# A change to a kernel

A Trainium2 kernel in raw Bass for eight cores. Each change is traced through the code before it is run; then its result is given, and at the end why.

## The inputs

From the reference program:

~~~python
D_MODEL = 1024
BATCH = 4
SEQ = 4096
DEPTH = 1
PLE_DIM = 256
HEAD_DIM = 64
DILATED_CFG = ((128, 1), (512, 4), (2048, 16))
N_GROUPS = 3
HEADS_PER_GROUP = 8
ATT_HEADS = N_GROUPS * HEADS_PER_GROUP
ATT_QKV = ATT_HEADS * HEAD_DIM
ATT_OUT = HEADS_PER_GROUP * HEAD_DIM
ROT_DIM = HEAD_DIM // 4
ROPE_THETA = 500000.0
GLA_HEADS = 4
GLA_DK = 128
GLA_DV = 256
GLA_KEY = GLA_HEADS * GLA_DK
GLA_VAL = GLA_HEADS * GLA_DV
GLA_GATE_RANK = 16
GLA_TAU = 16.0
GLA_CHUNK = 64
EPS = 1e-6
IN_SPLITS = (ATT_QKV, ATT_QKV, ATT_QKV, ATT_OUT,
             GLA_KEY, GLA_KEY, GLA_VAL, GLA_GATE_RANK, GLA_VAL,
             D_MODEL, D_MODEL)
IN_COLS = sum(IN_SPLITS)
def setup_inputs(seed: int = 0) -> dict:
    key = jax.random.key(seed)
    ks = jax.random.split(key, 18)
    f32 = jnp.float32
    def nrm(k, shape, fan_in):
        return jax.random.normal(k, shape, f32) * (fan_in ** -0.5)
    def gain(k, shape):
        return 1.0 + 0.1 * jax.random.normal(k, shape, f32)
    return {
        "x": jax.random.normal(ks[0], (BATCH, SEQ, D_MODEL), f32),
        "p": jax.random.normal(ks[1], (DEPTH, BATCH, SEQ, PLE_DIM), f32),
        "positions": jnp.broadcast_to(jnp.arange(SEQ, dtype=jnp.int32), (BATCH, SEQ)),
        "norm_g": gain(ks[2], (DEPTH, D_MODEL)),
        "w_in": nrm(ks[3], (DEPTH, D_MODEL, IN_COLS), D_MODEL),
        "qk_norm_q": gain(ks[4], (DEPTH, HEAD_DIM)),
        "qk_norm_k": gain(ks[5], (DEPTH, HEAD_DIM)),
        "gla_gate_w2": nrm(ks[6], (DEPTH, GLA_GATE_RANK, GLA_KEY), GLA_GATE_RANK),
        "gla_gate_b": 0.1 * jax.random.normal(ks[7], (DEPTH, GLA_KEY), f32),
        "gla_norm_g": gain(ks[8], (DEPTH, GLA_DV)),
        "w_att_proj": nrm(ks[9], (DEPTH, ATT_OUT, D_MODEL), ATT_OUT),
        "w_gla_proj": nrm(ks[10], (DEPTH, GLA_VAL, D_MODEL), GLA_VAL),
        "w_out": nrm(ks[11], (DEPTH, D_MODEL, D_MODEL), D_MODEL),
        "ple_norm_g": gain(ks[12], (DEPTH, D_MODEL)),
        "w_ple_gate": nrm(ks[13], (DEPTH, D_MODEL, D_MODEL), D_MODEL),
        "w_ple": nrm(ks[14], (DEPTH, PLE_DIM, D_MODEL), PLE_DIM),
    }
~~~

## The kernel

This version passes the check below. Parts that the changes do not touch are left out, as marked.

~~~python
import numpy as np
import ml_dtypes
import concourse.bass as bass
import concourse.mybir as mybir
from concourse.bass_utils import run_bass_kernel_spmd
F32 = mybir.dt.float32
BF16 = mybir.dt.bfloat16
I32 = mybir.dt.int32
AF = mybir.ActivationFunctionType
ALU = mybir.AluOpType
AX = mybir.AxisListType
NPBF = ml_dtypes.bfloat16
D = 1024
T = 2048
NT = T // 128
# ... lines 16 to 37 left out
        self.d, self.gidx, self.r, self.B, self.halo = d, gidx, r, B, halo
# ... lines 39 to 41 left out
        self.J = B - 16 // d
        self.kt, self.vt, self.qt = tile, tile + 1, tile + 2
        self.prev_halo = False
def _schedule():
    blocks, NB = _blocks()
# ... lines 47 to 49 left out
        for (r, B, halo, bid) in blocks[d]:
# ... lines 51 to 59 left out
GRP, NB = _schedule()
ALLB = [b for g in GRP for b in g]
# ... lines 62 to 64 left out
for _b in ALLB:
    FREED_BY[_b.kt] = ("k_free", _b.n + 1)
    FREED_BY[_b.vt] = ("v_free", _b.n + 1)
# ... lines 68 to 84 stand in the diff
        cols = ((0, C_QA + gi * 512, 512), (512, C_KA + gi * 512, 512), (1024, C_VA + gi * 512, 512))
# ... lines 86 to 91 stand in the diff
    def __init__(self, nc):
# ... lines 93 to 96 left out
        self.banks = [nc.alloc_psum_tensor("bank%d" % i, [128, 512], F32).ap() for i in range(8)]
        self.bankb = [b.bitcast(BF16) for b in self.banks]
# ... lines 99 to 104 left out
        self.pT_d = din("pT", [256, T], F32)
# ... lines 106 to 114 left out
        self.w_in = din("w_in", [D, 10256], F32)
# ... lines 116 to 123 left out
    def alloc(self, name, shape, dt):
        nbytes = int(np.prod(shape[1:])) * (4 if dt in (F32, I32) else 2)
        off = (self.top + 63) // 64 * 64
        self.top = off + nbytes
        assert self.top <= 229344, ("SBUF overflow", self.top)
        self.count += 1
        return self.nc.alloc_sbuf_tensor_at("%s_%d" % (name, self.count), list(shape), dt, offset=off).ap()
    def ring(self, name, n, shape, dt):
        return [self.alloc(name, shape, dt) for _ in range(n)]
    def sbuf(self):
        self.top = 16512
        self.cbf = self.alloc("cbf", [128, 13 * 128], BF16)
        self.ident = self.cbf[:, 0:128]
# ... lines 137 to 151 stand in the diff
        XBASE = self.top
        self.wbuf = self.ring("wbuf", 2, [128, 8, 1536], BF16)
        XW = self.top
        self.cosg = self.alloc("cosg", [128, NB, 2, 16], F32)
        self.sing = self.alloc("sing", [128, NB, 2, 16], F32)
        XA = self.top
# ... lines 158 to 164 stand in the diff
        self.top = base
        self.stg1 = self.ring("stg", 3, [128, 512], F32)
        self.xt = self.ring("xt", 6, [128, D], F32)
# ... lines 168 to 179 left out
        self.top = base
        self.stg2 = self.ring("stg", 4, [128, 512], F32)
        self.ost = self.ring("ost", 3, [128, 2, 260], BF16)
# ... lines 183 to 191 left out
        self.qT = self.ring("qT", 4, [128, 4, 128], BF16)
        self.kT = self.ring("kT", 5, [128, 4, 128], BF16)
# ... lines 194 to 197 left out
    def sbuf_gla(self, base):
        self.top = base
        self.ubT = self.alloc("ubT", [128, 8, T], BF16)
# ... lines 201 to 212 left out
        self.lgl = [vb[:, c, 1024:1536] for c in (3, 4, 5)]
# ... lines 214 to 216 left out
        self.ktk = [gb[:, 4 * i:4 * i + 4, 1296:1424] for i in range(2)]
# ... lines 218 to 221 left out
        self.ss3 = self.alloc("ss", [128, 4], F32)
# ... lines 223 to 234 stand in the diff
        self.stg4 = self.ring("stg", 4, [128, 8, 128], F32)
# ... lines 236 to 259 stand in the diff
SIGNALS = (
# ... lines 261 to 263 left out
    "v_one", "k_mm", "v_mm", "q_mm", "k_free", "v_free", "q_free", "sqk", "sqq", "ssq", "lnv", "rs", "rt1", "rt2",
    "gtab", "rot", "tr", "kT", "qT", "scores", "ex", "pv", "pvA_out", "pvB_out", "rl", "uab", "ua_tr", "ua", "w2_cast", "gprod",
    "st_out0", "st_out1", "st_out2", "nat_in0", "nat_in1", "nat_in2",
# ... lines 267 to 275 stand in the diff
    sp = nc.sync
    for dst, src in ((m.cbf, m.cbf_d), (m.trif, m.trif_d), (m.ngT, m.ng_d), (m.pngT, m.png_d), (m.gqb, m.gq_d),
                     (m.gkb, m.gk_d), (m.gqk, m.gqk_d), (m.gnb, m.gn_d), (m.w2aug, m.w2_d)):
        sp.dma_start(out=dst, in_=src).then_inc(s["const_in"], 16)
    sp.dma_start(out=m.posi, in_=m.posb).then_inc(s["pos_in"], 16)
    sp.dma_start(out=m.invt, in_=m.invf).then_inc(s["pos_in"], 16)
# ... lines 282 to 288 left out
        sp.dma_start(out=m.stg3[c % 2], in_=m.w_in[c * 128:(c + 1) * 128, C_VG:C_VG + 1024]).then_inc(
            s["wv_in%d" % (c % 2)], 16)
# ... lines 291 to 293 left out
def sp_norm(nc, m, s):
    sp = nc.sync
# ... lines 296 to 298 left out
        sp.dma_start(out=m.xt[j % 6], in_=m.xs[j * 128:(j + 1) * 128, :]).then_inc(s["x_in%d" % (j % 6)], 16)
    x_load(0)
    x_load(1)
    for j in range(32):
        if j + 2 < 32:
            x_load(j + 2)
        if j < 24:
            if j >= 3:
                sp.wait_ge(s["w1_cast"], j - 2)
            b, o, c0, w, c = FIRST_STEPS[j]
            sp.dma_start(out=m.stg1[j % 3][:, 0:w], in_=m.w_in[c * 128:(c + 1) * 128, c0:c0 + w]).then_inc(
                s["w1_in%d" % (j % 3)], 16)
def sp_attention(nc, m, s):
    sp = nc.sync
# ... lines 313 to 321 stand in the diff
                    sp.wait_ge(s["st_out%d" % k], 16 * len(range(k, 32, 3)))
            if b.J >= 3:
                sp.wait_ge(s["pv"], 4 * (32 + b.J - 3) + 4)
# ... lines 325 to 327 left out
        if c is not None and c.d != 1:
            sp.wait_ge(s["pvA_out"], c.m + 1)
            sp.wait_ge(s["pvB_out"], c.m + 1)
# ... lines 331 to 357 stand in the diff
    for fc in range(1, 8):
        steps += [("fc", fc, p) for p in range(4)]
# ... lines 360 to 365 stand in the diff
def merge_on_dve(step):
    return step[0] == "fc" and FC_PART[step[2]][2]
MERGE_DVE = [sum(1 for x in MERGE_STEPS[:k] if merge_on_dve(x)) for k in range(len(MERGE_STEPS) + 1)]
MERGE_ACT = [k - MERGE_DVE[k] for k in range(len(MERGE_STEPS) + 1)]
# ... lines 370 to 374 left out
def sp_merge(nc, m, s):
    sp = nc.sync
# ... lines 377 to 384 stand in the diff
            else:
                sp.wait_ge(s["m_casta"], MERGE_ACT[k - 3])
        st = m.stg4[k % 4]
        if step[0] == "fc":
            src, nch = srcs[step[2]]
            fc = step[1]
# ... lines 391 to 410 stand in the diff
        sp.dma_start(out=m.xt5[J % 3], in_=m.xs[T + J * 128:T + (J + 1) * 128, :]).then_inc(s["xr_in%d" % (J % 3)], 16)
# ... lines 412 to 430 left out
        pv = m.bankb[j % 4][:, 0:1024].rearrange("p (c t) -> p c t", t=128)
# ... lines 432 to 434 left out
def pe_attention(nc, m, s):
# ... lines 436 to 438 left out
    def project(b, tile, col, done):
        W = m.wbuf[b.gidx % 2][:, :, col:col + 512]
# ... lines 441 to 443 left out
        for c in range(8):
            mm = pe.matmul(m.banks[tile % 3], lhsT=m.hsrc(b.L0, 128, b.d, c), rhs=W[:, c, :], start=(c == 0), stop=(c == 7))
        mm.then_inc(s[done], 1)
    def transposes(b):
        pvw = m.bankb[3].rearrange("p (w c t) -> p w c t", w=2, t=128)
        if b.n >= 1:
# ... lines 450 to 457 stand in the diff
            for c in range(4):
                t = pe.transpose(out=pvw[:, w, c, :], in_=flat[:, c * 128:(c + 1) * 128], identity=m.ident)
        t.then_inc(s["tr"], 1)
    def out_transposes(e):
# ... lines 462 to 468 stand in the diff
            pe.wait_ge(s["ua"], e.J)
        for k in range(4):
            t = pe.transpose(out=pvt[:, k, :], in_=flat[:, k * 128:(k + 1) * 128], identity=m.ident)
        t.then_inc(s["ua_tr"], 1)
    def scores(b, st):
        call = 2 * b.m + st
        msk = m.mask4h if b.prev_halo else m.mask4
        kT, pkT, qT = m.kT[b.n % 5], m.kT[(b.n - 1) % 5], m.qT[b.m % 4]
# ... lines 477 to 495 left out
        J = b.J
# ... lines 497 to 504 left out
    def pv(b, st, which):
        e = 4 * b.m + 2 * st + which
        V, pV, PT = m.V[b.n % 7], m.V[(b.n - 1) % 7], m.PT[e % 4]
        bank = m.banks[6 + st]
# ... lines 509 to 513 left out
        for pi in range(2):
# ... lines 515 to 518 left out
            mm = pe.matmul(reg, lhsT=PT[:, (2 * pi + 1) * 128:(2 * pi + 2) * 128], rhs=V[:, h, :], start=False, stop=True,
# ... lines 520 to 534 stand in the diff
            pv(c, 0, 0)
            pv(c, 0, 1)
# ... lines 537 to 551 stand in the diff
    pe = nc.tensor
    pe.wait_ge(s["w2_cast"], 72)
# ... lines 554 to 573 left out
        pe.matmul(m.banks[5], lhsT=m.glr[j % 3], rhs=m.w2aug, start=True, stop=True).then_inc(s["lgt_ps"], 1)
# ... lines 575 to 607 left out
        for half in range(2):
# ... lines 609 to 615 left out
        tv = m.bankb[3][:, 0:512].rearrange("p (h t) -> p h t", t=128)
# ... lines 617 to 681 left out
    for k, (tg, which, fc) in enumerate(Z_TILES):
        W = m.Wzg if which == "g" else m.Wza
# ... lines 684 to 689 left out
def pe_merge(nc, m, s):
    pe = nc.tensor
    pe.wait_ge(s["z_out"], 48)
    for it in range(32):
# ... lines 694 to 700 left out
        for p, (poff, src, nk, goff) in enumerate(((0, m.uaT, 4, 4), (12, m.ubT, 8, 20))):
# ... lines 702 to 708 left out
            if it >= 2:
                pe.wait_ge(s["sg"], 2 * (it - 2) + p + 1)
# ... lines 711 to 759 stand in the diff
    act.wait_ge(s["const_in"], 144)
    for k, dst in enumerate((m.sinT, m.cosT)):
# ... lines 762 to 769 left out
def act_norm(nc, m, s):
    act = nc.scalar
    def stats(j):
        col = m.ss1[:, j:j + 1]
        act.wait_ge(s["x_in%d" % (j % 6)], 16 * (j // 6 + 1))
        if j >= 1:
            act.wait_ge(s["x_sq"], j)
        act.activation(out=m.junk, in_=m.xt[j % 6], func=AF.Square, accum_out=col).then_inc(s["x_sq"], 1)
        act.wait_ge(s["x_sq"], j + 1)
        act.activation(out=col, in_=col, func=AF.Sqrt, scale=1.0 / D, bias=EPS).then_inc(s["x_root"], 1)
    stats(0)
    stats(1)
    for j in range(32):
        if j + 2 < 32:
            stats(j + 2)
        if j % 2 == 0:
            act.wait_ge(s["x_tr"], j + 1)
            dst = (m.hTh if j < 16 else m.hTo)[:, :, (j % 16) * 128:(j % 16 + 1) * 128]
            pv = m.bankb[j % 4][:, 0:1024].rearrange("p (c t) -> p c t", t=128)
            act.activation(out=dst, in_=pv, func=AF.Copy).then_inc(s["hT_act"], 1)
def act_attention(nc, m, s):
# ... lines 791 to 793 left out
    act.wait_ge(s["w1_cast"], 24)
    act.wait_ge(s["x_sq"], 32)
# ... lines 796 to 802 stand in the diff
        if k >= 2:
            act.wait_ge(s[TILE_DONE[k - 2][0]], TILE_DONE[k - 2][1])
# ... lines 805 to 816 stand in the diff
                act.wait_ge(s["ssq"], a.n + a.m - 1)
            act.activation(out=m.sqs[(a.n + a.m) % 2], in_=m.banks[a.kt % 3], func=AF.Square, scale=0.125).then_inc(
# ... lines 819 to 821 left out
        if a is not None:
# ... lines 823 to 826 left out
            act.activation(out=m.V[a.n % 7][:, :, 0:64], in_=m.banks[a.vt % 3].rearrange("p (h e) -> p h e", e=64),
                           func=AF.Copy).then_inc(s["v_free"], 1)
        if c is not None and c.d != 1:
            act.wait_ge(s["pv"], 4 * c.m + 4)
# ... lines 831 to 858 stand in the diff
            act.activation(out=m.sqs[(a.n + a.m + 1) % 2], in_=m.banks[a.qt % 3], func=AF.Square, scale=0.125).then_inc(
                s["sqq"], 1)
# ... lines 861 to 863 left out
    for which in range(2):
# ... lines 865 to 905 left out
        for half in range(2):
# ... lines 907 to 916 left out
        J = j - 16
# ... lines 918 to 962 left out
def act_merge(nc, m, s):
# ... lines 964 to 966 left out
    def casts(ks):
        for k in ks:
# ... lines 969 to 972 left out
            st = m.stg4[k % 4]
            if step[0] == "fc":
                nch, off, _ = FC_PART[step[2]]
                fc = step[1]
                if fc >= 3:
                    act.wait_ge(s["y_ps"], 8 * (fc - 2))
                act.activation(out=m.wfc[fc % 3][:, off:off + nch, :], in_=st[:, 0:nch, :], func=AF.Copy).then_inc(
# ... lines 980 to 986 stand in the diff
            else:
                act.activation(out=dst, in_=flat, func=AF.Copy).then_inc(s["m_casta"], 1)
# ... lines 989 to 998 left out
def act_final(nc, m, s):
# ... lines 1000 to 1029 stand in the diff
    v.tensor_copy(out=m.posf, in_=m.posi).then_inc(s["posf"], 1)
# ... lines 1031 to 1057 left out
    v.tensor_tensor(out=m.gprod, in0=m.gqk[:, 0:1], in1=m.gqk[:, 1:2], op=ALU.mult).then_inc(s["gprod"], 1)
    v.wait_ge(s["table"], 2)
    for w, gain in enumerate((m.gkb, m.gqb)):
        for half in range(2):
# ... lines 1062 to 1068 left out
def dve_norm(nc, m, s):
    v = nc.vector
    v.wait_ge(s["const_in"], 144)
    def normalise(j):
        col = m.ss1[:, j:j + 1]
        v.wait_ge(s["x_root"], j + 1)
        v.reciprocal(out=col, in_=col).then_inc(s["x_rec"], 1)
        v.wait_ge(s["x_rec"], j + 1)
        if j >= 4:
            v.wait_ge(s["x_tr"], j - 3)
        v.tensor_scalar(out=m.xn[j % 4], in0=m.xt[j % 6], scalar1=col, scalar2=None, op0=ALU.mult).then_inc(s["xn"], 1)
    def cast(k):
        _, o, c0, w, c = FIRST_STEPS[k]
# ... lines 1082 to 1086 left out
    for j in range(32):
# ... lines 1088 to 1091 left out
        if j % 2 == 1:
            v.wait_ge(s["x_tr"], j + 1)
            dst = (m.hTh if j < 16 else m.hTo)[:, :, (j % 16) * 128:(j % 16 + 1) * 128]
            pv = m.bankb[j % 4][:, 0:1024].rearrange("p (c t) -> p c t", t=128)
            v.tensor_copy(out=dst, in_=pv).then_inc(s["hT_dve"], 1)
        if 1 <= j <= 24:
            cast(j - 1)
def dve_attention(nc, m, s):
    v = nc.vector
    v.wait_ge(s["gtab"], 1)
    v.wait_ge(s["x_sq"], 32)
# ... lines 1103 to 1116 stand in the diff
            v.wait_ge(s["rt2"], n - 1)
        if n >= 3:
            v.wait_ge(s["tr"], n - 2)
        v.tensor_tensor(out=m.t16[n % 2][:, w], in0=bank[:, :, 0:16], in1=m.rs[x].to_broadcast([128, 8, 16]), op=ALU.mult)
        v.tensor_tensor(out=m.kqn[n % 3][:, w, :, 16:64], in0=bank[:, :, 16:64], in1=m.rs[x].to_broadcast([128, 8, 48]),
                        op=ALU.mult).then_inc(s[done], 1)
    def rotary(a):
        nw = 1 if a.halo else 2
        t = m.t16[a.n % 2][:, 0:nw]
        swapped = t.rearrange("p w h (a b) -> p w h a b", a=2)[:, :, :, 1::-1, :]
        cb = m.cosg[:, a.n, 0:nw].unsqueeze(2).to_broadcast([128, nw, 8, 16])
        v.wait_ge(s["k_free"], a.n + 1)
        if not a.halo:
            v.wait_ge(s["q_free"], a.m + 1)
        if a.n >= 1:
            v.wait_ge(s["rot"], a.n)
        v.tensor_tensor(out=m.rt1[:, 0:nw], in0=t, in1=cb, op=ALU.mult).then_inc(s["rt1"], 1)
        sb = m.sing[:, a.n, 0:nw].unsqueeze(2).to_broadcast([128, nw, 8, 16])
        v.tensor_tensor(out=m.rt2[:, 0:nw].rearrange("p w h (a b) -> p w h a b", a=2), in0=swapped,
                        in1=sb.rearrange("p w h (a b) -> p w h a b", a=2), op=ALU.mult).then_inc(s["rt2"], 1)
        v.wait_ge(s["rt1"], a.n + 1)
        v.wait_ge(s["rt2"], a.n + 1)
        v.tensor_tensor(out=m.kqn[a.n % 3][:, 0:nw, :, 0:16], in0=m.rt1[:, 0:nw], in1=m.rt2[:, 0:nw], op=ALU.add).then_inc(
            s["rot"], 1)
    def merged(c, st):
        J = c.J
        b4 = m.banks[6 + st][:, 0:260].rearrange("p (h e) -> p h e", e=65)
        v.wait_ge(s["pv"], 4 * c.m + 2 * st + 2)
        if J >= 1:
            v.wait_ge(s["uab"], 2 * J + st - 1)
        v.reciprocal(out=m.rl[st], in_=b4[:, :, 64]).then_inc(s["rl"], 1)
        v.wait_ge(s["rl"], 2 * J + st + 1)
        if J >= 2:
            v.wait_ge(s["ua_tr"], J - 1)
# ... lines 1151 to 1186 stand in the diff
    v.wait_ge(s["v_mm"], NB)
    v.wait_ge(s["pv"], 192)
    v.wait_ge(s["ua"], 16)
# ... lines 1190 to 1226 left out
        v.tensor_copy(out=m.ktk[j % 2], in_=m.bankb[3][:, 0:512].rearrange("p (h t) -> p h t", t=128)).then_inc(s["ktk"], 1)
# ... lines 1228 to 1235 left out
    def chunk_b(j):
        J = j - 16
# ... lines 1238 to 1253 left out
        if J >= 0:
            v.wait_ge(s["ors"], J + 1)
            if J >= 2:
                v.wait_ge(s["ub_ps"], J - 1)
            for h in range(4):
# ... lines 1259 to 1269 stand in the diff
    v = nc.vector
    v.wait_ge(s["ubT"], 16)
    v.wait_ge(s["ub_ps"], 16)
    v.wait_ge(s["kv_ps"], 62)
    v.wait_ge(s["o_ps"], 32)
# ... lines 1275 to 1285 stand in the diff
        v.tensor_tensor(out=dst, in0=dst, in1=m.sz[k % 2], op=ALU.mult).then_inc(s["z_out"], 1)
# ... lines 1287 to 1309 left out
        v.tensor_tensor(out=m.y1[it % 2], in0=B[0], in1=m.sg[0], op=ALU.mult).then_inc(s["y1"], 1)
# ... lines 1311 to 1319 left out
def dve_final(nc, m, s):
    v = nc.vector
    v.wait_ge(s["y_ps"], 64)
# ... lines 1323 to 1366 stand in the diff
    pool.wait_ge(s["x_sq"], 32)
# ... lines 1368 to 1372 left out
    for J in range(NT):
# ... lines 1374 to 1390 left out
    ident = np.eye(128, dtype=np.float32)
# ... lines 1392 to 1403 left out
    blocks, NB = _blocks()
    half = 8
# ... lines 1406 to 1424 left out
    for core in range(8):
# ... lines 1426 to 1452 left out
    for core in range(8):
# ... lines 1454 to 1456 left out
~~~

## The check

Each version is built for the chip and then run in the instruction-level simulator with its race detector on. The run must end, and the outputs must be finite and agree with the reference within bounds. A version can fail by a data race, a semaphore race, a deadlock, NaN or inf, wrong values, a read of memory that it has not written, or a refusal by the build. The simulator fills memory that was never written with NaN and refuses most reads of bytes that still belong to an earlier tile.

## Change 1, to the kernel above

~~~diff
--- before.py
+++ after.py
@@ -68,17 +68,18 @@
     if not _b.halo:
         FREED_BY[_b.qt] = ("q_free", _b.m + 1)
 TILE_DONE = [FREED_BY[_t] for _b in ALLB for _t in ([_b.kt] if _b.halo else [_b.kt, _b.qt])]
-def n_iter(g):
-    return len(GRP[g]) + 3
+GROUP_START = [0, len(GRP[0]), len(GRP[0]) + len(GRP[1]), NB]
 def iterations():
-    for g in range(3):
-        L = GRP[g]
-        for i in range(n_iter(g) + (1 if g == 2 else 0)):
-            a = L[i] if i < len(L) else None
-            b = L[i - 2] if 0 <= i - 2 < len(L) else None
-            c = L[i - 3] if 0 <= i - 3 < len(L) and not L[i - 3].halo else None
-            e = L[i - 4] if 0 <= i - 4 < len(L) and g == 2 and not L[i - 4].halo else None
-            yield g, i, a, b, c, e
+    for i in range(NB + 4):
+        a = ALLB[i] if i < NB else None
+        b = ALLB[i - 2] if 0 <= i - 2 < NB else None
+        c = ALLB[i - 3] if 0 <= i - 3 < NB and not ALLB[i - 3].halo else None
+        e = ALLB[i - 4] if i - 4 >= GROUP_START[2] and not ALLB[i - 4].halo else None
+        yield i, a, b, c, e
+def weight_steps(i):
+    g = 0 if i < GROUP_START[1] else 1 if i < GROUP_START[2] else 2
+    k = i - GROUP_START[g]
+    return range(24 * g + min(2 * k, 24), 24 * g + min(2 * k + 2, 24))
 def group_steps(g):
     if g < 2:
         gi = GROUPS[g + 1][1]
@@ -86,6 +87,7 @@
     else:
         cols = ((0, C_QG, 512), (512, C_KG, 512), (1024, C_GLR, 16))
     return [((g + 1) % 2, o, c0, w, c) for (o, c0, w) in cols for c in range(8)]
+NEXT_STEPS = [x for g in range(3) for x in group_steps(g)]
 FIRST_STEPS = [(0, o, c0, 512, c) for (o, c0) in ((0, C_QA + 1024), (512, C_KA + 1024), (1024, C_VA + 1024))
                for c in range(8)]
 class Memory:
@@ -137,15 +139,21 @@
         self.tri = self.cbf[:, 4 * 128:5 * 128]
         self.mask4 = self.cbf[:, 5 * 128:9 * 128]
         self.mask4h = self.cbf[:, 9 * 128:13 * 128]
-        self.trif = self.alloc("trif", [128, 128], F32)
         self.ngT = self.alloc("ngT", [128, 8], F32)
         self.pngT = self.alloc("pngT", [128, 8], F32)
+        dead = self.top
+        self.trif = self.alloc("trif", [128, 128], F32)
         self.gqb = self.alloc("gqb", [128, 64], F32)
         self.gkb = self.alloc("gkb", [128, 64], F32)
         self.gnb = self.alloc("gnb", [128, 256], F32)
         self.w2aug = self.alloc("w2aug", [32, 512], F32)
         self.gqk = self.alloc("gqk", [128, 2], F32)
         self.gprod = self.alloc("gprod", [128, 1], F32)
+        end = self.top
+        self.top = dead
+        self.pTb = [self.alloc("pTb", [128, T], BF16)]
+        assert self.top <= end
+        self.top = end
         self.hTo = self.alloc("hTo", [128, 8, T], BF16)
         self.hTh = self.alloc("hTh", [128, 8, T], BF16)
         self.uaT = self.alloc("uaT", [128, 4, T], BF16)
@@ -158,7 +166,7 @@
         self.sbuf_norm(XA)
         self.sbuf_attention(XA)
         X3 = self.sbuf_gla(XW)
-        self.sbuf_z(XBASE)
+        self.sbuf_z()
         self.sbuf_merge(XBASE, XW, X3)
         self.sbuf_final(XBASE, X3)
     def sbuf_norm(self, base):
@@ -223,12 +231,12 @@
         self.junk3 = self.alloc("junk", [128, 256], BF16)
         self.ubb = self.ring("ubb", 2, [128, 1024], BF16)
         return X3
-    def sbuf_z(self, base):
-        self.top = base
-        self.stgz = self.ring("stg", 3, [128, 1024], F32)
-        self.Wzg = self.alloc("Wzg", [128, 8, 1024], BF16)
-        self.Wza = self.alloc("Wza", [128, 8, 512], BF16)
-        self.sz = self.ring("sz", 2, [128, 512], F32)
+    def sbuf_z(self):
+        flat = self.hTh.rearrange("p c t -> p (c t)")
+        self.Wzg = flat[:, 0:8192].rearrange("p (c n) -> p c n", c=8)
+        self.Wza = flat[:, 8192:12288].rearrange("p (c n) -> p c n", c=8)
+        stage = flat[:, 12288:16384].bitcast(F32)
+        self.stgz = [stage[:, 0:1024], stage[:, 1024:2048]]
     def sbuf_merge(self, base, limit, X3):
         self.yT = self.hTh
         self.top = base
@@ -236,24 +244,29 @@
         self.wfc = self.ring("wfc", 3, [128, 28, 128], BF16)
         self.sg = self.ring("sg", 2, [128, 512], F32)
         self.y1 = self.ring("yb", 2, [128, 512], F32)
+        self.sz = self.y1
         assert self.top <= limit
         self.top = X3
         self.Wo = self.alloc("Wo", [128, 8, 1024], BF16)
         self.Wpg = self.alloc("Wpg", [128, 8, 1024], BF16)
         self.Wpl = self.alloc("Wpl", [128, 2, 1024], BF16)
+        self.pTb.append(self.alloc("pTb", [128, T], BF16))
     def sbuf_final(self, base, limit):
+        first = self.hTo.rearrange("p c t -> p (c t)").bitcast(F32)
+        second = self.ubT.rearrange("p c t -> p (c t)").bitcast(F32)
+        self.x1 = [(first if J < 8 else second)[:, (J % 8) * 1024:(J % 8 + 1) * 1024] for J in range(NT)]
+        third = self.uaT.rearrange("p c t -> p (c t)")
         self.top = base
-        self.stg5 = self.ring("stg", 3, [128, 1024], F32)
-        self.pTb = self.alloc("pTb", [128, 2, T], BF16)
+        fourth = self.alloc("xnT", [128, 8192], BF16)
+        self.xnT = [(third if J < 8 else fourth)[:, (J % 8) * 1024:(J % 8 + 1) * 1024].rearrange("p (c t) -> p c t", t=128)
+                    for J in range(NT)]
         self.xt5 = self.ring("xr", 3, [128, D], F32)
-        self.x1 = self.ring("xo", 3, [128, D], F32)
-        self.xn5 = self.ring("xm", 3, [128, D], BF16)
-        self.xnT = self.ring("xnT", 2, [128, 8, 128], BF16)
-        self.sg5 = self.ring("sgp", 2, [128, D], F32)
         self.o5 = self.ring("of", 2, [128, D], F32)
+        self.xn5 = self.ring("xm", 2, [128, D], BF16)
         self.junk5 = self.alloc("junk", [128, D], BF16)
         self.ss5 = self.alloc("ss", [128, NT], F32)
-        assert self.top <= limit
+        self.sg5 = self.xt5[0:2]
+        assert self.top <= limit, (self.top, limit)
     def hsrc(self, L0, n, step, c):
         src, s = (self.hTh, L0) if L0 < T else (self.hTo, L0 - T)
         return src[:, c, s:s + (n - 1) * step + 1:step]
@@ -267,9 +280,9 @@
     "wv_in0", "wv_in1", "wv_cast", "s_zero", "glr_ps", "glr", "lgt_ps", "ef", "sp", "lgh", "lgl", "k_ps", "q_ps",
     "cum_ps", "ek", "eq", "v_ps", "vg", "ktT", "qtT", "kt_ps", "ktk", "att_ps", "am", "o_ps", "kv_ps", "stmp", "Sb", "Sf",
     "osq", "oln", "ors", "ubb", "ub_ps", "ubT",
-    "z_in0", "z_in1", "z_in2", "z_cast", "z_ps", "sz", "z_out",
+    "z_in0", "z_in1", "z_cast", "z_ps", "sz", "z_out",
     "m_in0", "m_in1", "m_in2", "m_in3", "m_castd", "m_casta", "y_ps", "sg", "y1", "y2", "yT",
-    "f_in0", "f_in1", "f_in2", "f_cast", "xr_in0", "xr_in1", "xr_in2", "o_mm", "x1", "f_sq", "f_root", "f_rec", "xm",
+    "xr_in0", "xr_in1", "xr_in2", "o_mm", "x1", "f_sq", "f_root", "f_rec", "xm",
     "f_tr", "xnT", "ple_mm", "pg_mm", "sg5", "sg5m", "of", "out_st0", "out_st1",
 )
 def sp_program(nc, m, s):
@@ -313,9 +326,7 @@
     sp.wait_ge(s["xn"], 32)
     sp.wait_ge(s["w1_cast"], 24)
     sp.wait_ge(s["x_tr"], 32)
-    step = 0
-    for g, i, a, b, c, e in iterations():
-        steps = group_steps(g)
+    for i, a, b, c, e in iterations():
         if b is not None and b.d == 1 and not b.halo:
             if b.J == 0:
                 for k in range(3):
@@ -331,27 +342,25 @@
             row0 = (512 * c.J + c.r) if c.d == 4 else c.r
             sp.dma_start(out=m.scr[c.d][row0:row0 + 127 * c.d + 1:c.d, :],
                          in_=m.ost[c.m % 3].rearrange("p b e -> p (b e)")).then_inc(s["st_out%d" % (c.m % 3)], 16)
-        for k in range(2 * i, min(2 * i + 2, len(steps))):
-            _, o, c0, w, cc = steps[k]
+        for step in weight_steps(i):
+            _, o, c0, w, cc = NEXT_STEPS[step]
             if step >= 4:
                 sp.wait_ge(s["w2_cast"], step - 3)
             sp.dma_start(out=m.stg2[step % 4][:, 0:w], in_=m.w_in[cc * 128:(cc + 1) * 128, c0:c0 + w]).then_inc(
                 s["w2_in%d" % (step % 4)], 16)
-            step += 1
 Z_STEPS = [("g", c) for c in range(8)] + [("a", c) for c in range(8)]
 def sp_z(nc, m, s):
     sp = nc.sync
     for k, (which, c) in enumerate(Z_STEPS):
         if k == 0:
-            sp.wait_ge(s["v_ps"], 64)
-            sp.wait_ge(s["ktk"], 32)
-            sp.wait_ge(s["kv_ps"], 62)
-            sp.wait_ge(s["ub_ps"], 16)
-        if k >= 3:
-            sp.wait_ge(s["z_cast"], k - 2)
+            sp.wait_ge(s["v_ps"], 32)
+            sp.wait_ge(s["k_ps"], 16)
+            sp.wait_ge(s["glr_ps"], 17)
+        if k >= 2:
+            sp.wait_ge(s["z_cast"], k - 1)
         c0, w = (C_ZG, 1024) if which == "g" else (C_ZA, 512)
-        sp.dma_start(out=m.stgz[k % 3][:, 0:w], in_=m.w_in[c * 128:(c + 1) * 128, c0:c0 + w]).then_inc(
-            s["z_in%d" % (k % 3)], 16)
+        sp.dma_start(out=m.stgz[k % 2][:, 0:w], in_=m.w_in[c * 128:(c + 1) * 128, c0:c0 + w]).then_inc(
+            s["z_in%d" % (k % 2)], 16)
 def merge_steps():
     later = [("Wo", c) for c in range(8)] + [("Wpg", c) for c in range(8)] + [("Wpl", c) for c in range(2)]
     steps = [("fc", 0, p) for p in range(4)]
@@ -360,6 +369,7 @@
         steps += [("big",) + x for x in later[:3]]
         later = later[3:]
     steps += [("big",) + x for x in later]
+    steps += [("big", "pT", x) for x in range(4)]
     return steps
 MERGE_STEPS = merge_steps()
 FC_PART = ((4, 0, False), (8, 4, True), (8, 12, False), (8, 20, True))
@@ -377,8 +387,11 @@
     srcs = ((m.w_pa, 4), (m.w_in[:, C_GA:C_GA + 1024], 8), (m.w_pb, 8), (m.w_in[:, C_GB:C_GB + 1024], 8))
     for k, step in enumerate(MERGE_STEPS):
         if k == 0:
-            sp.wait_ge(s["z_cast"], 16)
-            sp.wait_ge(s["z_ps"], 48)
+            sp.wait_ge(s["v_ps"], 64)
+            sp.wait_ge(s["ktk"], 32)
+            sp.wait_ge(s["kv_ps"], 62)
+            sp.wait_ge(s["o_ps"], 32)
+            sp.wait_ge(s["lgl"], 32)
         if k >= 4:
             if merge_on_dve(MERGE_STEPS[k - 4]):
                 sp.wait_ge(s["m_castd"], MERGE_DVE[k - 3])
@@ -391,20 +404,21 @@
             sp.dma_start(out=st[:, 0:nch, :],
                          in_=src.rearrange("(c p) n -> p c n", p=128)[:, :, fc * 128:(fc + 1) * 128]).then_inc(
                 s["m_in%d" % (k % 4)], 16)
+        elif step[1] == "pT":
+            c, h = step[2] // 2, step[2] % 2
+            sp.dma_start(out=st.rearrange("p a b -> p (a b)"),
+                         in_=m.pT_d[c * 128:(c + 1) * 128, h * 1024:(h + 1) * 1024]).then_inc(s["m_in%d" % (k % 4)], 16)
         else:
             src = {"Wo": m.w_out, "Wpg": m.w_pg, "Wpl": m.w_ple}[step[1]]
             c = step[2]
             sp.dma_start(out=st.rearrange("p a b -> p (a b)"), in_=src[c * 128:(c + 1) * 128, :]).then_inc(
                 s["m_in%d" % (k % 4)], 16)
-F_STEPS = [(c, h) for c in range(2) for h in range(2)]
 def sp_final(nc, m, s):
     sp = nc.sync
     sp.wait_ge(s["yT"], 32)
-    for k, (c, h) in enumerate(F_STEPS):
-        if k >= 3:
-            sp.wait_ge(s["f_cast"], k - 2)
-        sp.dma_start(out=m.stg5[k % 3], in_=m.pT_d[c * 128:(c + 1) * 128, h * 1024:(h + 1) * 1024]).then_inc(
-            s["f_in%d" % (k % 3)], 16)
+    sp.wait_ge(s["y_ps"], 64)
+    sp.wait_ge(s["m_castd"], MERGE_DVE[-1])
+    sp.wait_ge(s["m_casta"], MERGE_ACT[-1])
     for J in range(NT):
         if J >= 3:
             sp.wait_ge(s["x1"], 2 * (J - 2))
@@ -450,8 +464,8 @@
             pe.wait_ge(s["kT"], b.n)
         if b.m >= 1:
             pe.wait_ge(s["qT"], b.m)
-        if b.d == 1 and b.J >= 2:
-            pe.wait_ge(s["ua"], b.J - 1)
+        if b.d == 1 and b.J >= 3:
+            pe.wait_ge(s["ua"], b.J - 2)
         pe.wait_ge(s["rot"], b.n + 1)
         for w in range(1 if b.halo else 2):
             flat = m.kqn[b.n % 3][:, w].rearrange("p h e -> p (h e)")
@@ -462,7 +476,7 @@
         pvt = m.bankb[3][:, 0:512].rearrange("p (c t) -> p c t", t=128)
         flat = m.uab[e.J % 2].rearrange("p h e -> p (h e)")
         pe.wait_ge(s["uab"], 2 * e.J + 2)
-        last = GRP[2][min(e.J + 2, 16)]
+        last = GRP[2][min(e.J + 3, 16)]
         pe.wait_ge(s["kT"], last.n + 1)
         pe.wait_ge(s["qT"], last.m + 1)
         if e.J >= 1:
@@ -520,15 +534,17 @@
                            skip_group_check=True)
         mm.then_inc(s["pv"], 1)
     pe.wait_ge(s["v_one"], 7)
-    steps_done = 0
-    for g, i, a, b, c, e in iterations():
-        if i == 0 and g > 0:
-            steps_done += len(group_steps(g - 1))
-            pe.wait_ge(s["w2_cast"], steps_done)
+    for i, a, b, c, e in iterations():
+        if i in GROUP_START[1:3]:
+            pe.wait_ge(s["w2_cast"], 24 * GROUP_START.index(i))
         if c is not None:
             scores(c, 0)
+        if b is not None:
+            transposes(b)
         if a is not None:
             project(a, a.kt, 512, "k_mm")
+        if e is not None:
+            out_transposes(e)
         if c is not None:
             if c.d == 1:
                 others(c, 0)
@@ -537,15 +553,11 @@
             scores(c, 1)
         if a is not None:
             project(a, a.vt, 1024, "v_mm")
-        if e is not None:
-            out_transposes(e)
         if c is not None:
             if c.d == 1:
                 others(c, 1)
             pv(c, 1, 0)
             pv(c, 1, 1)
-        if b is not None:
-            transposes(b)
         if a is not None and not a.halo:
             project(a, a.qt, 0, "q_mm")
 def pe_gla(nc, m, s):
@@ -711,49 +723,52 @@
             for c in range(8):
                 mm = pe.matmul(B[2 * p + 1], lhsT=wt[:, goff + c, :], rhs=m.hTo[:, c, tok], start=(c == 0), stop=(c == 7))
             mm.then_inc(s["y_ps"], 1)
-FINAL_BANK = {"o": (0, 1), "t": 2, "p": (3, 4), "g": (5, 6)}
 def pe_final(nc, m, s):
     pe = nc.tensor
     pe.wait_ge(s["yT"], 32)
     pe.wait_ge(s["m_casta"], MERGE_ACT[-1])
-    pe.wait_ge(s["f_cast"], 4)
     def out_proj(J):
         for half in range(2):
-            if J >= 1:
-                pe.wait_ge(s["x1"], 2 * (J - 1) + half + 1)
+            if J >= 2:
+                pe.wait_ge(s["x1"], 2 * (J - 2) + half + 1)
             for c in range(8):
-                mm = pe.matmul(m.banks[half], lhsT=m.yT[:, c, J * 128:(J + 1) * 128],
+                mm = pe.matmul(m.banks[2 * (J % 2) + half], lhsT=m.yT[:, c, J * 128:(J + 1) * 128],
                                rhs=m.Wo[:, c, half * 512:(half + 1) * 512], start=(c == 0), stop=(c == 7))
             mm.then_inc(s["o_mm"], 1)
     def transposes(J):
         pe.wait_ge(s["xm"], J + 1)
-        if J >= 1:
-            pe.wait_ge(s["xnT"], J)
-        tv = m.bankb[2].rearrange("p (c t) -> p c t", t=128)
+        if J >= 2:
+            pe.wait_ge(s["xnT"], J - 1)
+        tv = m.bankb[4 + J % 2].rearrange("p (c t) -> p c t", t=128)
         for c in range(8):
-            t = pe.transpose(out=tv[:, c, :], in_=m.xn5[J % 3][:, c * 128:(c + 1) * 128], identity=m.ident)
+            t = pe.transpose(out=tv[:, c, :], in_=m.xn5[J % 2][:, c * 128:(c + 1) * 128], identity=m.ident)
         t.then_inc(s["f_tr"], 1)
-    def gate(J):
+    def ple(J):
         for half in range(2):
-            if J >= 1:
-                pe.wait_ge(s["sg5m"], 2 * (J - 1) + half + 1)
+            if J >= 2:
+                pe.wait_ge(s["sg5m"], 2 * (J - 2) + half + 1)
             for c in range(2):
-                mm = pe.matmul(m.banks[3 + half], lhsT=m.pTb[:, c, J * 128:(J + 1) * 128],
+                mm = pe.matmul(m.banks[4 * (J % 2) + half], lhsT=m.pTb[c][:, J * 128:(J + 1) * 128],
                                rhs=m.Wpl[:, c, half * 512:(half + 1) * 512], start=(c == 0), stop=(c == 1))
             mm.then_inc(s["ple_mm"], 1)
+    def gate(J):
         pe.wait_ge(s["xnT"], J + 1)
         for half in range(2):
-            if J >= 1:
-                pe.wait_ge(s["sg5"], 2 * (J - 1) + half + 1)
+            if J >= 2:
+                pe.wait_ge(s["sg5"], 2 * (J - 2) + half + 1)
             for c in range(8):
-                mm = pe.matmul(m.banks[5 + half], lhsT=m.xnT[J % 2][:, c, :],
+                mm = pe.matmul(m.banks[4 * (J % 2) + 2 + half], lhsT=m.xnT[J][:, c, :],
                                rhs=m.Wpg[:, c, half * 512:(half + 1) * 512], start=(c == 0), stop=(c == 7))
             mm.then_inc(s["pg_mm"], 1)
-    out_proj(0)
+    for J in range(NT + 2):
+        if J < NT:
+            out_proj(J)
+        if J >= 2:
+            transposes(J - 2)
+    pe.wait_ge(s["x1"], 32)
+    pe.wait_ge(s["xnT"], 16)
     for J in range(NT):
-        if J + 1 < NT:
-            out_proj(J + 1)
-        transposes(J)
+        ple(J)
         gate(J)
 def act_program(nc, m, s):
     act = nc.scalar
@@ -796,7 +811,6 @@
     act.wait_ge(s["x_root"], 32)
     act.wait_ge(s["v_one"], 7)
     act.wait_ge(s["gprod"], 1)
-    cast = 0
     own_before = None
     def inverse_root(k):
         act.wait_ge(s["ssq"], k + 1)
@@ -805,12 +819,29 @@
         act.activation(out=m.rs[k % 2], in_=m.ssq[k % 2], func=AF.Ln, bias=EPS).then_inc(s["lnv"], 1)
         act.wait_ge(s["lnv"], k + 1)
         act.activation(out=m.rs[k % 2], in_=m.rs[k % 2], func=AF.Exp, scale=-0.5).then_inc(s["rs"], 1)
-    for g, i, a, b, c, e in iterations():
+    def weights(i):
+        for k in weight_steps(i):
+            buf, o, c0, w, cc = NEXT_STEPS[k]
+            act.wait_ge(s["w2_in%d" % (k % 4)], 16 * (k // 4 + 1))
+            if k in (24, 48):
+                first = GRP[k // 24][0]
+                act.wait_ge(s["k_mm"], first.n)
+                act.wait_ge(s["v_mm"], first.n)
+                act.wait_ge(s["q_mm"], first.m)
+            act.activation(out=m.wbuf[buf][:, cc, o:o + w], in_=m.stg2[k % 4][:, 0:w], func=AF.Copy,
+                           scale=m.ngT[:, cc:cc + 1]).then_inc(s["w2_cast"], 1)
+    for i, a, b, c, e in iterations():
         if c is not None:
             act_exp(nc, m, s, c, 0)
         if own_before is not None:
             inverse_root(own_before.n + own_before.m + 1)
         own_before = a if a is not None and not a.halo else None
+        if b is not None and not b.halo:
+            pvw = m.bankb[3].rearrange("p (w c t) -> p w c t", w=2, t=128)
+            act.wait_ge(s["tr"], b.n + 1)
+            if b.m >= 4:
+                act.wait_ge(s["scores"], 2 * (b.m - 3))
+            act.activation(out=m.qT[b.m % 4], in_=pvw[:, 1], func=AF.Copy, scale=m.gprod).then_inc(s["qT"], 1)
         if a is not None:
             act.wait_ge(s["k_mm"], a.n + 1)
             if a.n + a.m >= 2:
@@ -831,28 +862,7 @@
             if c.m >= 3:
                 act.wait_ge(s["st_out%d" % (c.m % 3)], 16 * (c.m // 3))
             act.activation(out=m.ost[c.m % 3][:, 1, :], in_=m.banks[7][:, 0:260], func=AF.Copy).then_inc(s["pvB_out"], 1)
-        if b is not None and not b.halo:
-            pvw = m.bankb[3].rearrange("p (w c t) -> p w c t", w=2, t=128)
-            act.wait_ge(s["tr"], b.n + 1)
-            act.wait_ge(s["kT"], b.n + 1)
-            if b.m >= 4:
-                act.wait_ge(s["scores"], 2 * (b.m - 3))
-            act.activation(out=m.qT[b.m % 4], in_=pvw[:, 1], func=AF.Copy, scale=m.gprod).then_inc(s["qT"], 1)
-        steps = group_steps(g)
-        for k in range(2 * i - 2, min(2 * i, len(steps))):
-            if k < 0:
-                continue
-            buf, o, c0, w, cc = steps[k]
-            act.wait_ge(s["w2_in%d" % (cast % 4)], 16 * (cast // 4 + 1))
-            if k == 0:
-                first = GRP[g][0]
-                if first.n >= 1:
-                    act.wait_ge(s["k_mm"], first.n)
-                    act.wait_ge(s["v_mm"], first.n)
-                    act.wait_ge(s["q_mm"], first.m)
-            act.activation(out=m.wbuf[buf][:, cc, o:o + w], in_=m.stg2[cast % 4][:, 0:w], func=AF.Copy,
-                           scale=m.ngT[:, cc:cc + 1]).then_inc(s["w2_cast"], 1)
-            cast += 1
+        weights(i)
         if a is not None and not a.halo:
             act.wait_ge(s["q_mm"], a.m + 1)
             act.wait_ge(s["ssq"], a.n + a.m)
@@ -980,7 +990,10 @@
                     s["m_casta"], 1)
                 continue
             flat = st.rearrange("p a b -> p (a b)")
-            dst = {"Wo": m.Wo, "Wpg": m.Wpg, "Wpl": m.Wpl}[step[1]][:, step[2], :]
+            if step[1] == "pT":
+                dst = m.pTb[step[2] // 2][:, (step[2] % 2) * 1024:(step[2] % 2 + 1) * 1024]
+            else:
+                dst = {"Wo": m.Wo, "Wpg": m.Wpg, "Wpl": m.Wpl}[step[1]][:, step[2], :]
             if step[1] == "Wpg":
                 act.activation(out=dst, in_=flat, func=AF.Copy, scale=m.pngT[:, step[2]:step[2] + 1]).then_inc(
                     s["m_casta"], 1)
@@ -1000,30 +1013,31 @@
     act = nc.scalar
     act.wait_ge(s["yT"], 32)
     act.wait_ge(s["y_ps"], 64)
-    act.wait_ge(s["f_cast"], 4)
+    act.wait_ge(s["m_casta"], MERGE_ACT[-1])
+    act.wait_ge(s["m_castd"], MERGE_DVE[-1])
     def stats(J):
         col = m.ss5[:, J:J + 1]
         act.wait_ge(s["x1"], 2 * J + 2)
         if J >= 1:
             act.wait_ge(s["f_sq"], J)
-        act.activation(out=m.junk5, in_=m.x1[J % 3], func=AF.Square, accum_out=col).then_inc(s["f_sq"], 1)
+        act.activation(out=m.junk5, in_=m.x1[J], func=AF.Square, accum_out=col).then_inc(s["f_sq"], 1)
         act.wait_ge(s["f_sq"], J + 1)
         act.activation(out=col, in_=col, func=AF.Sqrt, scale=1.0 / D, bias=EPS).then_inc(s["f_root"], 1)
-    stats(0)
+    for J in range(NT + 2):
+        if J < NT:
+            stats(J)
+        if J >= 2:
+            act.wait_ge(s["f_tr"], J - 1)
+            tv = m.bankb[4 + J % 2].rearrange("p (c t) -> p c t", t=128)
+            act.activation(out=m.xnT[J - 2], in_=tv, func=AF.Copy).then_inc(s["xnT"], 1)
+    act.wait_ge(s["x1"], 32)
     for J in range(NT):
-        act.wait_ge(s["f_tr"], J + 1)
-        if J >= 2:
-            act.wait_ge(s["pg_mm"], 2 * (J - 1))
-        tv = m.bankb[2].rearrange("p (c t) -> p c t", t=128)
-        act.activation(out=m.xnT[J % 2], in_=tv, func=AF.Copy).then_inc(s["xnT"], 1)
-        if J + 1 < NT:
-            stats(J + 1)
         for half in range(2):
             hc = slice(half * 512, (half + 1) * 512)
             act.wait_ge(s["pg_mm"], 2 * J + half + 1)
             if J >= 2:
                 act.wait_ge(s["of"], 2 * (J - 2) + half + 1)
-            act.activation(out=m.sg5[J % 2][:, hc], in_=m.banks[5 + half], func=AF.Sigmoid).then_inc(s["sg5"], 1)
+            act.activation(out=m.sg5[J % 2][:, hc], in_=m.banks[4 * (J % 2) + 2 + half], func=AF.Sigmoid).then_inc(s["sg5"], 1)
 def dve_program(nc, m, s):
     v = nc.vector
     v.wait_ge(s["pos_in"], 32)
@@ -1103,14 +1117,16 @@
     v.wait_ge(s["x_tr"], 32)
     v.wait_ge(s["xn"], 32)
     v.wait_ge(s["w1_cast"], 24)
-    def norm_tile(n_tile, sq_sem, sq_count, tile, n, w, done):
-        bank = m.banks[tile % 3].rearrange("p (h e) -> p h e", e=64)
+    def sums(n_tile, sq_sem, sq_count):
         x = n_tile % 2
         v.wait_ge(s[sq_sem], sq_count)
         if n_tile >= 2:
             v.wait_ge(s["lnv"], n_tile - 1)
         v.tensor_reduce(out=m.ssq[x], in_=m.sqs[x].rearrange("p (h e) -> p h e", e=64), axis=AX.X, op=ALU.add).then_inc(
             s["ssq"], 1)
+    def norm_tile(n_tile, tile, n, w, done):
+        bank = m.banks[tile % 3].rearrange("p (h e) -> p h e", e=64)
+        x = n_tile % 2
         v.wait_ge(s["rs"], n_tile + 1)
         if n >= 2:
             v.wait_ge(s["rt1"], n - 1)
@@ -1151,36 +1167,39 @@
         v.tensor_tensor(out=m.uab[J % 2][:, 4 * st:4 * st + 4, :], in0=b4[:, :, 0:64],
                         in1=m.rl[st].to_broadcast([128, 4, 64]), op=ALU.mult).then_inc(s["uab"], 1)
     own_before = None
-    for g, i, a, b, c, e in iterations():
-        if own_before is not None:
-            p = own_before
-            norm_tile(p.n + p.m + 1, "sqq", p.m + 1, p.qt, p.n, 1, "q_free")
-            rotary(p)
+    for i, a, b, c, e in iterations():
+        p = own_before
         own_before = a if a is not None and not a.halo else None
-        if c is not None:
-            if c.d != 1:
-                v.wait_ge(s["pv"], 4 * c.m + 2)
-                if c.m >= 3:
-                    v.wait_ge(s["st_out%d" % (c.m % 3)], 16 * (c.m // 3))
-                v.tensor_copy(out=m.ost[c.m % 3][:, 0, :], in_=m.banks[6][:, 0:260]).then_inc(s["pvA_out"], 1)
-            else:
-                merged(c, 0)
-        if a is not None:
-            norm_tile(a.n + a.m, "sqk", a.n + 1, a.kt, a.n, 0, "k_free")
-            if a.halo:
-                rotary(a)
-        if e is not None:
-            v.wait_ge(s["ua_tr"], e.J + 1)
-            pvt = m.bankb[3][:, 0:512].rearrange("p (c t) -> p c t", t=128)
-            v.tensor_copy(out=m.uaT[:, :, e.J * 128:(e.J + 1) * 128], in_=pvt).then_inc(s["ua"], 1)
-        if c is not None and c.d == 1:
-            merged(c, 1)
+        if p is not None:
+            sums(p.n + p.m + 1, "sqq", p.m + 1)
         if b is not None:
             pvw = m.bankb[3].rearrange("p (w c t) -> p w c t", w=2, t=128)
             v.wait_ge(s["tr"], b.n + 1)
             if b.n >= 5 and OWN_THROUGH[b.n - 4]:
                 v.wait_ge(s["scores"], 2 * OWN_THROUGH[b.n - 4])
             v.tensor_copy(out=m.kT[b.n % 5], in_=pvw[:, 0]).then_inc(s["kT"], 1)
+        if p is not None:
+            norm_tile(p.n + p.m + 1, p.qt, p.n, 1, "q_free")
+            rotary(p)
+        if a is not None:
+            sums(a.n + a.m, "sqk", a.n + 1)
+        if e is not None:
+            v.wait_ge(s["ua_tr"], e.J + 1)
+            pvt = m.bankb[3][:, 0:512].rearrange("p (c t) -> p c t", t=128)
+            v.tensor_copy(out=m.uaT[:, :, e.J * 128:(e.J + 1) * 128], in_=pvt).then_inc(s["ua"], 1)
+        if c is not None and c.d != 1:
+            v.wait_ge(s["pv"], 4 * c.m + 2)
+            if c.m >= 3:
+                v.wait_ge(s["st_out%d" % (c.m % 3)], 16 * (c.m // 3))
+            v.tensor_copy(out=m.ost[c.m % 3][:, 0, :], in_=m.banks[6][:, 0:260]).then_inc(s["pvA_out"], 1)
+        elif c is not None:
+            merged(c, 0)
+        if a is not None:
+            norm_tile(a.n + a.m, a.kt, a.n, 0, "k_free")
+            if a.halo:
+                rotary(a)
+        if c is not None and c.d == 1:
+            merged(c, 1)
 def dve_gla(nc, m, s):
     v = nc.vector
     v.wait_ge(s["w2_cast"], 72)
@@ -1259,11 +1278,22 @@
                 v.scalar_tensor_tensor(out=m.ubb[J % 2][:, h * 256:(h + 1) * 256],
                                        in0=m.banks[6 + h // 2][:, (h % 2) * 256:(h % 2 + 1) * 256],
                                        scalar=m.ss3[:, h:h + 1], in1=m.gnb, op0=ALU.mult, op1=ALU.mult).then_inc(s["ubb"], 1)
+    def z_cast(k):
+        which, c = Z_STEPS[k]
+        W, w = (m.Wzg, 1024) if which == "g" else (m.Wza, 512)
+        v.wait_ge(s["z_in%d" % (k % 2)], 16 * (k // 2 + 1))
+        v.tensor_scalar(out=W[:, c, :], in0=m.stgz[k % 2][:, 0:w], scalar1=m.ngT[:, c:c + 1], scalar2=None,
+                        op0=ALU.mult).then_inc(s["z_cast"], 1)
     v.wait_ge(s["s_zero"], 5)
     gate_b(0)
     chunk_a(0)
     for j in range(32):
         chunk_b(j)
+        if j >= 18:
+            z_cast(j - 18)
+        if j == 31:
+            z_cast(14)
+            z_cast(15)
         if j + 1 < 32:
             chunk_a(j + 1)
 def dve_z(nc, m, s):
@@ -1275,11 +1305,6 @@
     v.wait_ge(s["ktk"], 32)
     v.wait_ge(s["am"], 16)
     v.wait_ge(s["lgl"], 32)
-    for k, (which, c) in enumerate(Z_STEPS):
-        W, w = (m.Wzg, 1024) if which == "g" else (m.Wza, 512)
-        v.wait_ge(s["z_in%d" % (k % 3)], 16 * (k // 3 + 1))
-        v.tensor_scalar(out=W[:, c, :], in0=m.stgz[k % 3][:, 0:w], scalar1=m.ngT[:, c:c + 1], scalar2=None,
-                        op0=ALU.mult).then_inc(s["z_cast"], 1)
     for k, (tg, which, fc) in enumerate(Z_TILES):
         dst = (m.ubT if which == "g" else m.uaT)[:, fc, tg * 512:(tg + 1) * 512]
         v.wait_ge(s["sz"], k + 1)
@@ -1323,44 +1348,32 @@
     v.wait_ge(s["m_casta"], MERGE_ACT[-1])
     v.wait_ge(s["m_castd"], MERGE_DVE[-1])
     v.wait_ge(s["yT"], 32)
-    for k, (c, h) in enumerate(F_STEPS):
-        v.wait_ge(s["f_in%d" % (k % 3)], 16 * (k // 3 + 1))
-        v.tensor_copy(out=m.pTb[:, c, h * 1024:(h + 1) * 1024], in_=m.stg5[k % 3]).then_inc(s["f_cast"], 1)
-    def residual(J):
+    for J in range(NT):
         for half in range(2):
             hc = slice(half * 512, (half + 1) * 512)
             v.wait_ge(s["o_mm"], 2 * J + half + 1)
             v.wait_ge(s["xr_in%d" % (J % 3)], 16 * (J // 3 + 1))
-            if J >= 3:
-                v.wait_ge(s["of"], 2 * (J - 3) + 2)
-                v.wait_ge(s["xm"], J - 2)
-                v.wait_ge(s["f_sq"], J - 2)
-            v.tensor_tensor(out=m.x1[J % 3][:, hc], in0=m.banks[half], in1=m.xt5[J % 3][:, hc], op=ALU.add).then_inc(
-                s["x1"], 1)
-    def normalise(J):
+            v.tensor_tensor(out=m.x1[J][:, hc], in0=m.banks[2 * (J % 2) + half], in1=m.xt5[J % 3][:, hc],
+                            op=ALU.add).then_inc(s["x1"], 1)
         col = m.ss5[:, J:J + 1]
+        v.wait_ge(s["x1"], 2 * J + 2)
         v.wait_ge(s["f_root"], J + 1)
         v.reciprocal(out=col, in_=col).then_inc(s["f_rec"], 1)
         v.wait_ge(s["f_rec"], J + 1)
-        if J >= 3:
-            v.wait_ge(s["f_tr"], J - 2)
-        v.tensor_scalar(out=m.xn5[J % 3], in0=m.x1[J % 3], scalar1=col, scalar2=None, op0=ALU.mult).then_inc(s["xm"], 1)
-    residual(0)
-    normalise(0)
+        if J >= 2:
+            v.wait_ge(s["f_tr"], J - 1)
+        v.tensor_scalar(out=m.xn5[J % 2], in0=m.x1[J], scalar1=col, scalar2=None, op0=ALU.mult).then_inc(s["xm"], 1)
     for J in range(NT):
-        if J + 1 < NT:
-            residual(J + 1)
-            normalise(J + 1)
         for half in range(2):
             hc = slice(half * 512, (half + 1) * 512)
             sg = m.sg5[J % 2][:, hc]
             v.wait_ge(s["sg5"], 2 * J + half + 1)
             v.wait_ge(s["ple_mm"], 2 * J + half + 1)
-            v.tensor_tensor(out=sg, in0=m.banks[3 + half], in1=sg, op=ALU.mult).then_inc(s["sg5m"], 1)
+            v.tensor_tensor(out=sg, in0=m.banks[4 * (J % 2) + half], in1=sg, op=ALU.mult).then_inc(s["sg5m"], 1)
             v.wait_ge(s["sg5m"], 2 * J + half + 1)
             if J >= 2:
                 v.wait_ge(s["out_st%d" % (J % 2)], 16 * (J // 2))
-            v.tensor_tensor(out=m.o5[J % 2][:, hc], in0=sg, in1=m.x1[J % 3][:, hc], op=ALU.add).then_inc(s["of"], 1)
+            v.tensor_tensor(out=m.o5[J % 2][:, hc], in0=sg, in1=m.x1[J][:, hc], op=ALU.add).then_inc(s["of"], 1)
 def pool_program(nc, m, s):
     pool = nc.gpsimd
     pool.wait_ge(s["xn"], 32)
~~~

### Trace

1. The diff, in order.
   - `iterations()` becomes one stream over `ALLB`; `weight_steps` and `NEXT_STEPS` are new.
   - `pTb[0]` overlays trif..w2aug. Wzg, Wza and stgz move into hTh; `sz = y1`; `pTb[1]` follows Wpl.
   - The final phase is re-laid: x1 in hTo/ubT, xnT in uaT/`fourth`, `sg5 = xt5[0:2]`. The z_in2 and f_* signals go.
   - SP: weight loop, z waits, merge waits, pT steps.
   - PE: transposes and out_transposes move earlier; the final phase is split in two.
   - ACT: the qT copy moves earlier and loses its wait on kT; weights(i); final.
   - DVE: `sums` split out, kT copy earlier, z_cast inside the chunk loop, final rewritten.

2. Weight stream. 48 own blocks plus 16, 4 and 1 halos give NB = 69 and starts 0, 32, 52 (pv 192 = 4*48 agrees). At i=0 steps 0,1; at i=11 steps 22,23; at i=12 an empty range; at i=32 steps 24,25; at i=52 steps 48,49. All 72 are issued, matching `w2_cast` 72. Does step 24 overwrite wbuf[0] while group 0 still projects? ACT waits `k_mm` and `v_mm` >= 32 and `q_mm` >= 16 first. PE at i=32 waits `w2_cast` 24, met by ACT at i=11. Closed.

3. Attention order for a cycle. At trip i PE transposes block i-2 after `rot` >= i-1. An own block rotates on DVE in trip i-1, a halo in trip i-2. DVE `sums(p)` needs `sqq` from ACT's trip i-1; `inverse_root` then has `ssq`; `norm_tile(p)` has `rs`. `sums(a)` needs `sqk`, which ACT gives after the qT copy, whose `tr` comes from PE early in trip i. Ring checks: a.qt waits the freeing of p.qt, done on DVE in the same trip. `norm_tile` waits `tr` >= n-2, PE trip i-1. No cycle shows.

4. Bank 3 sharing with out_transposes. For e at index e.J+1, b is at index e.J+3, so `GRP[2][min(e.J + 3, 16)]` is b. PE waits kT and qT of that block before overwriting. The next transposes wait `ua >= b.J - 2`, the previous trip's e. DVE copies kT(b) before uaT(e). Writes into the bank are covered.

5. Bank 3 readers. PE writes kT input to half w=0 and qT input to w=1 of the same 2 KiB bank, and one `t.then_inc(s["tr"], 1)` releases both. DVE: `v.wait_ge(s["tr"], b.n + 1)` then `tensor_copy(out=m.kT[...], in_=pvw[:, 0])`. ACT: `act.wait_ge(s["tr"], b.n + 1)`, a scores wait, then `activation(out=m.qT[...], in_=pvw[:, 1])`. The old `act.wait_ge(s["kT"], b.n + 1)` is deleted. Does another path order them? ACT passes `inverse_root`, which waits `ssq`, signalled by `sums(p)`; on DVE the kT copy comes after `sums(p)`, so `ssq` says nothing about it. DVE's kT wait is on `scores` of older blocks, never on `qT`. For a first own block after a halo, `own_before` is None and even that path is absent. So both engines can start on one bank and the same 128 partitions together. The Trainium skill's PSUM page says ScalarE-read with VectorE-read on one bank and quadrant raises the collision, disjoint columns included, and readers get wrong data. This stays open for all 48 own blocks.

6. Space. 16512 + 3328 = 19840; ngT and pngT end at 19936; trif starts at 19968 and w2aug ends at 24064. pTb[0] takes 19968..24064, under end 24132. hTo from 24192, hTh, uaT end at 106112 = XBASE; XW = 155264; ubT ends at 188032. If X3 stands there (the line is left out), Wo, Wpg, Wpl and pTb[1] add 40960: 228992, under 229344. Final: 16384+12288+8192+4096+2048+64 = 43072, ending at 149184. Fits.

7. hTh reuse. SP waits `v_ps` 32 (j=15 done at two each), `k_ps` 16, `glr_ps` 17; the PE lines are left out. DVE casts 0 to 13 at j=18..31, then 14 and 15; SP step k waits `z_cast` >= k-1. Total 16. ngT lies outside the overlay, so its scalars are intact.

8. wbuf region. sz at XBASE+41984 overlays wbuf[1] rows 5 and 6, where ktk[1] lies. ACT writes it after `z_ps`; PE reaches that after the ub transposes, which need `ubb` from chunk_b(31). stg4 at XBASE waits v_ps, ktk, kv_ps, o_ps and lgl. Ordered as far as printed.

9. pT casts. They come last in MERGE_STEPS, after casts that wait `y_ps` 40, itself behind `z_out` 48. gnb, trif and w2aug readers are then finished. The caller of `casts` is left out.

10. Final. At J=0 out_proj uses banks 0,1; at J=1 banks 2,3; at J=2 PE waits `x1` >= 1 and 2. transposes(J-2) and ACT's xnT[J-2] use the same parity of banks 4,5. DVE at J waits `f_tr` >= J-1, given by PE after out_proj(J). The last trips 16 and 17 finish 14 and 15. ple starts after `x1` 32 and `xnT` 16; sg5 over xt5 also waits `x1` 32. x1 over hTo/ubT waits `y_ps` 64. No cycle and no stale bank.

11. Weighing. Storage overlays, counts and final phase close on printed lines. What stays open is step 5: two engines reading one PSUM bank with nothing between them, where a wait formerly separated them. A detector that counts only pairs with a write would let it through; one that counts bank conflicts reports it in the first own block's trip. The forecast is a PSUM bank conflict, with a pass as the near alternative.

Verdict before the run: it fails with a data race (chance of passing: 45 in 100).

### Result

The version failed with a data race.

~~~text
PsumBankConflict: PSUM bank conflict (core 0): DVE READ(bank3) and the earlier Activation READ(bank3) both use PSUM bank 3, partitions 0-31, and nothing orders them: the earlier instruction is Activation instruction #104 and engine DVE is only synchronized with Activation instructions through #100.
Prior Instruction I-12255 : ACT Activation out=[dt.bfloat16@qT_69_111_set:[[512, 128], [1, 512]]] in=[dt.bfloat16@bank3_set+512:[[1024, 128], [1, 512]], 0, dt.float32@gprod_10_52_set:[[1, 128], [1, 1]], 0] func=ActivationFunctionType.Copy  update:S[s_qT]++1
Current Instruction I-16563 : DVE TensorCopy out=[dt.bfloat16@kT_74_116_set:[[512, 128], [1, 512]]] in=[dt.bfloat16@bank3_set:[[1024, 128], [1, 512]]]  update:S[s_kT]++1
~~~

## Trying a fix

Step 5 found this. The message's Activation instruction #104 is the `qT` copy from `bank3_set+512`; the DVE instruction is the `kT` copy from bank 3. The deleted `kT` wait is the missing edge. DVE copies first in its trip, so ACT should wait for it.

~~~diff
--- before.py
+++ after.py
@@ -840,4 +840,5 @@
             pvw = m.bankb[3].rearrange("p (w c t) -> p w c t", w=2, t=128)
             act.wait_ge(s["tr"], b.n + 1)
+            act.wait_ge(s["kT"], b.n + 1)
             if b.m >= 4:
                 act.wait_ge(s["scores"], 2 * (b.m - 3))
~~~

ACT now reads half w=1 of bank 3 only after DVE's `kT` count b.n + 1. DVE reaches that copy needing only `sums(p)`, `tr` and older `scores`, all available without this trip's `qT`, so no cycle forms. The next transposes still wait for both copies. No space or count changes. The remaining risk is a fault hidden behind the first one, in the storage reused inside hTh or in the waits of the left-out lines. Chance of passing: 82 in 100.

The patched version passed the check.

The run confirms that the conflict is gone and that no fault was hidden behind it for this check; the patched version was not run on a chip. The patch cures the fault, keeps the early `qT` copy and gives up the overlap of the two reads. A DVE wait on `qT` before own-block kT copies could serve too. "DVE copies first in its trip" is false: with `p` set, `sums(p.n + p.m + 1, "sqq", p.m + 1)` comes first.

## Why change 1 failed

The deciding rule is that two engines may not use one PSUM bank and quadrant unordered, reads included. It comes from the message and from the Trainium skill's PSUM page. Before the change, ACT's wait on `kT` protected these reads.

A chip could go wrong too: that page measured ScalarE-read with VectorE-read raising `PSUM_COLLISION` on 20/20 executes and mostly returning wrong data. This kernel was not run there.

The trace in hindsight. The forecast was right, and step 5 decided it.

Three side remarks are false, and none bears on the verdict. Step 1 says that the f_* signals go, but only `f_in0` to `f_in2` and `f_cast` do; `f_sq`, `f_root`, `f_rec` and `f_tr` stay. Step 5 says that `own_before` is None for a first own block after a halo. At trip i the value that guards `inverse_root` is for block i-1 while b is block i-2, so it is None where the block after b is a halo or there is none; in the last group the first own block is followed by another own block.

Step 11 left open whether read against read counts; the message settles that it does. It also says that the storage overlays close on printed lines, which is too strong: steps 6 to 9 rested partly on left-out lines, such as X3's place, PE's GLA lines and the caller of `casts`. The failing run does not settle those; the patched version keeps those lines and passes, which clears them for the simulator only. The trace named no second fault, and the passing run showed none.

To carry over. When a wait between two engines that use PSUM is deleted, check whether both still use the same bank in the same 32-partition quadrant, and whether another chain of waits orders them: two reads of disjoint columns need an order as much as a read and a write.
